# A change to a kernel

A Trainium2 kernel in raw Bass. Each change is traced through the code before it is run; then its result is given, and at the end why.

## The inputs

From the reference program:

~~~python
D_MODEL = 1024
BATCH = 1
SEQ = 256
DEPTH = 2
HEAD_DIM = 64
HEADS_PER_GROUP = 4
GROUP_WIDTH = HEADS_PER_GROUP * HEAD_DIM
N_MIXERS = 4
D_MIX = N_MIXERS * GROUP_WIDTH
MLA_Q_RANK = 192
MLA_KV_RANK = 128
MLA_NOPE_DIM = HEAD_DIM
MLA_ROPE_DIM = 32
MLA_V_DIM = HEAD_DIM
ROPE_THETA = 10000.0
Q_BLOCK = 128
MOBA_BLOCK = 256
MOBA_TOPK = 3
MOBA_Q_CHUNK = 32
CONV_WIDTH = 31
NUM_BUCKETS = 32
MAX_DISTANCE = 1024
NORM_EPS = 1e-6
COLS_MLA = MLA_Q_RANK + MLA_KV_RANK + MLA_ROPE_DIM
COLS_SB = 3 * GROUP_WIDTH
COLS_MOBA = 3 * GROUP_WIDTH
COLS_CONV = 2 * GROUP_WIDTH
COLS_GATE = D_MIX
D_IN_PROJ = COLS_MLA + COLS_SB + COLS_MOBA + COLS_CONV + COLS_GATE
SPLITS = [COLS_MLA, COLS_MLA + COLS_SB, COLS_MLA + COLS_SB + COLS_MOBA,
          COLS_MLA + COLS_SB + COLS_MOBA + COLS_CONV]
CHUNK = 64
N_MIXERS_2 = 2
GLA_HEADS = 4
GLA_DK = D_MODEL // 2
GLA_DV = D_MODEL
GLA_DK_HEAD = GLA_DK // GLA_HEADS
GLA_DV_HEAD = GLA_DV // GLA_HEADS
GLA_GATE_RANK = 16
MAX_REL = 128
def setup_inputs(seed=0):
    out = dict(first_inputs(seed))
    for name, value in second_inputs(seed + 1).items():
        if name != "x":
            out[name + "_2"] = value
    return out
def setup_inputs(seed=0):
    import zlib
    import numpy as np
    out = dict(_drawn_inputs(seed))
    spreads = {}
    factors = {'mla_q_norm_g': 5.222,
     'mla_kv_norm_g': 2.984,
     'conv_ln_b': 3.386,
     'gla_b_gk_2': 7.111,
     'gla_g_norm_2': 23.59,
     'att_b_in_2': 7.52,
     'att_rel_bias_2': 5.903}
    for name, (base, spread) in spreads.items():
        noise = np.random.default_rng([zlib.crc32(name.encode()), seed]).standard_normal(out[name].shape)
        drawn = base * np.exp(spread * noise) if base else spread * noise
        out[name] = __import__('jax').numpy.asarray(drawn.astype(out[name].dtype))
    for name, factor in factors.items():
        out[name] = (out[name] * factor).astype(out[name].dtype)
    return out
~~~

## The kernel

This version passes the check below. Parts that the changes do not touch are left out, as marked.

~~~python
from contextlib import ExitStack
import math
import concourse.bass as bass
from concourse import mybir
import numpy as np
F32 = mybir.dt.float32
U32 = mybir.dt.uint32
I32 = mybir.dt.int32
ALU = mybir.AluOpType
ACT = mybir.ActivationFunctionType
P = 128
S = 256
NT = S // P
D = 1024
KC = D // P
DEPTH = 2
EPS = 1e-6
ROOT_GUESS = 0x5F3759DF
H = 4
HD = 64
QR, KVR, RD = 192, 128, 32
MLA_IN = QR + KVR + RD
QD = HD + RD
# ... lines 24 to 28 left out
NEG = -3.0e38
UNIT = 2048
SLOTS = 6
W1 = 18
A1 = 12
U1 = W1 + A1
T1 = U1 // SLOTS
ORDER = "wwwawwawwawawawa" "wawawawa" "wwawwa"
W_AT = [n for n, c in enumerate(ORDER) if c == "w"]
A_AT = [n for n, c in enumerate(ORDER) if c == "a"]
assert (len(W_AT), len(A_AT)) == (W1, A1)
(U_MLA0, U_MLA1, U_CA, U_CG, U_BQ, U_BK, U_V0, U_V1, U_CQ, U_CK, U_G0, U_G1, U_G2, U_G3,
 U_O0, U_O1, U_O2, U_O3) = W_AT
U_GATE = (U_G0, U_G1, U_G2, U_G3)
C_PRE, C_QG, C_KVG, C_DWW, C_DWB, C_LNG, C_LNB, C_PWB = 0, 8, 10, 11, 73, 75, 77, 79
NCOL = 81
M_UQ, M_UKV, M_PW = 0, 768, 1280
NSMALL = 1792
# ... lines 47 to 56 left out
B_ADA, B_LNG, B_LNB, B_GN, B_QK = 0, 64, 88, 112, 120
# ... lines 58 to 60 left out
NG = 16 + AG
N_GLA = DEPTH * U1
# ... lines 63 to 65 left out
SEVEN = GROUPS - 1
GW_AT = [w + w // 2 for w in range(12)] + [NG - 4 + w for w in range(4)]
GA_AT = [3 * a + 2 for a in range(6)] + [18 + a for a in range(AG - 6)]
ADA_1 = [N_GLA + n for n in GA_AT] + [N_FF0 + 3 + 3 * g for g in range(SEVEN - 1)] + [N_FF0 + 2 + 3 * (SEVEN - 1)]
# ... lines 70 to 74 left out
        self.sem, self.per = sem, per
    def at(self, layer, k):
        return layer * self.per + k if self.per else k
class Chain:
    def __init__(self, eng, sem):
        self.eng, self.sem, self.n = eng, sem, 0
    def do(self, ins):
        ins.then_inc(self.sem, 1)
        self.n += 1
    def pass_waits(self):
        self.eng.sem_inc(self.sem, 1)
        self.n += 1
    def sync(self, back=0):
        self.eng.wait_ge(self.sem, self.n - back)
def build(nc, x, units, cols, small, post_g, consts, onehot, rel_bias, ccol, crow_in, colb_in, ada_rows,
          ln_rows, low_in, gk_in, att_line, v_row, out):
    with ExitStack() as ctx:
        def sb(name, shape, dt=F32):
            return ctx.enter_context(nc.sbuf_tensor(name, shape, dt))
        def sem(name):
            return ctx.enter_context(nc.semaphore(name))
        def event(name, per):
            return Event(sem(name), per)
# ... lines 98 to 105 stand in the diff
        ZB = ((G[2], 0, 512), (G[3], 512, 512), (A[0], 1024, 256), (A[1], 1280, 256))
        ZPOS = (0, 2, 1, 3)
        zeros = sb("zeros", [P, 512], mybir.dt.bfloat16)
        raw = sb("raw", [P, SLOTS, UNIT])
        xt = sb("xt", [P, NT, D])
        xs = sb("xs", [P, NT, D])
        hT = sb("hT", [P, KC, S])
        gateT = sb("gateT", [P, KC, S])
        yT = sb("yT", [P, KC, S])
        ada = sb("ada", [P, 2 * D])
        acc = sb("acc", [P, DEPTH, 4 * KC])
# ... lines 117 to 135 left out
        guess = sb("guess", [P, 8], I32)
        nt0 = sb("nt0", [P, 8])
        nt1 = sb("nt1", [P, 8])
        rs = sb("rs", [P, 8])
        probs = sb("probs", [P, 2, 384])
        probsT = sb("probsT", [P, 2, 384])
        mx = sb("mx", [P, 2, 2])
        nm = sb("nm", [P, 2, 2])
        rsum = sb("rsum", [P, 2, 2])
        rinv = sb("rinv", [P, 2, 2])
        bst = sb("bst", [P, NT, 12])
# ... lines 147 to 153 stand in the diff
        wgk = sb("wgk", [17, GLA])
        arena = sb("arena", [P, ARENA])
        def views(offset=0):
            at = [offset]
            def view(*dims):
                n = math.prod(dims)
                assert at[0] + n <= ARENA, "the arena is full"
                v = arena[:, at[0]:at[0] + n]
                at[0] += n
                names = "abcd"[:len(dims)]
                if len(dims) == 1:
                    return v
                return v.rearrange(f"p ({' '.join(names)}) -> p {' '.join(names)}", **dict(zip(names, dims)))
            return view
# ... lines 168 to 170 left out
        gb = view1(D)
# ... lines 172 to 176 left out
        kn = view1(NT, H, QD)
        va = view1(NT, H, HD)
        qT = view1(H, S)
        kT = view1(H, S)
        rt = view1(4, NT, H, 16)
        qkB = view1(2, 2, S)
        qkC = view1(2, 2, S)
        vBC = view1(NT, 2 * GW)
        spl = view1(1536)
        lbeta = view1(1536)
        nl = view1(1536)
        th = view1(2, S)
        xg = view1(2, TAPS - 1 + S)
        cacc = view1(2, S)
# ... lines 191 to 196 stand in the diff
        shsc = view2(4 * KC)
        ucoef = view2(4, 2, KC)
        ytmp = view2(NT, D)
        stay = 3 * D + 2 * D + 4 * KC + 8 * KC + NT * D
        view3 = views(stay)
# ... lines 202 to 226 left out
        used = [sem(f"used{i}") for i in range(SLOTS)]
# ... lines 228 to 231 left out
        layer_in, sm_in, gb_in = event("layer_in", 16), event("sm_in", 16), event("gb_in", 16)
        act_step, dve_step = sem("act_step"), sem("dve_step")
# ... lines 234 to 265 left out
        ptp_ready, pt_ready, pv_ready = (event(n, 8) for n in ("ptp_ready", "pt_ready", "pv_ready"))
        osb_ready = event("osb_ready", 1)
        y_ready = event("y_ready", 5)
        conv_ready = event("conv_ready", 2)
# ... lines 270 to 282 stand in the diff
        us_act, us_dve = event("us_act", 3 * KC // 2), event("us_dve", KC // 2)
        xn_ready, xu_ready = event("xn_ready", 2), event("xu_ready", 1)
# ... lines 285 to 311 left out
        mix_tsum = four(flat(xs))
        MIX_SUMS = [four(flat((ytmp, gateT)[u % 2])) for u in range(7)]
# ... lines 314 to 318 left out
        MIX_OUT += [[gateT[:, 2 * u + c].rearrange("p (t n) -> p t n", t=NT) for c in range(2)] for u in range(2)]
        mix_tmp = [b[:, 0:384].rearrange("p (i n) -> p i n", i=3) for b in (
            ken.rearrange("p t h d -> p (t h d)"), cum.rearrange("p h s -> p (h s)"))]
        msum_ready, mtsum_ready, mix_drained = (sem(n) for n in ("msum_ready", "mtsum_ready", "mix_drained"))
# ... lines 323 to 337 stand in the diff
        def _(sp):
            sp.dma_start(cact[:], ccol).then_inc(ccol_in, 16)
# ... lines 340 to 342 left out
            for s in range(SLOTS):
                sp.dma_start(raw[:, s, :], units[s, :, :]).then_inc(landed[s], 16)
# ... lines 345 to 348 left out
            with sp.Fori(1, N_UNITS // SLOTS) as i:
                for s in range(SLOTS):
                    sp.wait_ge(used[s], i)
                    sp.dma_start(raw[:, s, :], units[i * SLOTS + s, :, :]).then_inc(landed[s], 16)
# ... lines 353 to 357 left out
        def _(pool):
# ... lines 359 to 361 left out
            pool.memset(eps_x[:], EPS).then_inc(eps_ready, 1)
# ... lines 363 to 447 left out
            pool.wait_ge(gate_used.sem, 4)
# ... lines 449 to 454 left out
        def _(act):
            ch = Chain(act, act_step)
            def head_exp(h0, j, scale):
                b = j % 2
                act.wait_ge(nm_ready.sem, h0 + j + 1)
                ch.do(act.activation(probs[:, b, 0:P], probs[:, b, 0:P], ACT.Exp, scale=scale,
                                     bias=nm[:, b, 0:1], accum_out=rsum[:, b, 0:1]))
                act.activation(probs[:, b, P:384], probs[:, b, P:384], ACT.Exp, scale=scale,
                               bias=nm[:, b, 1:2], accum_out=rsum[:, b, 1:2]).then_inc(exp_ready.sem, 1)
            def head_copy(h0, j, banks, again=False):
                b = j % 2
                act.wait_ge(ptp_ready.sem, h0 + j + 1)
                if j >= 2 or again:
                    act.wait_ge(pv_ready.sem, h0 + j - 1)
                act.activation(probsT[:, b, :], banks[b][:, 0:384], ACT.Copy).then_inc(pt_ready.sem, 1)
# ... lines 470 to 473 left out
            def x_square(l, t):
                act.wait_ge(x_new.sem, x_new.at(l, t + 1))
                ch.do(act.activation(nl[:, 0:D], xt[:, t, :], ACT.Square, accum_out=ssx[:, t:t + 1]))
                ch.sync()
# ... lines 478 to 488 stand in the diff
                    for i in range(4):
                        c = 4 * q + i
                        act.activation(hT[:, c, t * P:(t + 1) * P], HB[t][q][:, i * P:(i + 1) * P], ACT.Copy,
                                       scale=pre[:, l, c:c + 1]).then_inc(ht_act.sem, 1)
            def root_of(s, t):
# ... lines 494 to 500 stand in the diff
                        c = 4 * q + i
                        act.activation(hT[:, c, t * P:(t + 1) * P], banks[q][:, i * P:(i + 1) * P], ACT.Identity,
                                       scale=ucoef[:, s, 0, c:c + 1], bias=ucoef[:, s, 1, c:c + 1]).then_inc(us_act.sem, 1)
# ... lines 504 to 506 left out
            act.wait_ge(pre_in, 16 * DEPTH)
            layer_input(0, 0)
            for l in range(DEPTH):
# ... lines 510 to 512 left out
                wait_used(act, T1 * l, U_MLA1)
                for t in range(NT):
                    act.activation(mu[:, t, :], A[t][:, 0:MLA_IN], ACT.Copy).then_inc(mu_ready.sem, 1)
                act.wait_ge(mu_ready.sem, mu_ready.at(l, 2))
                for t in range(NT):
                    ch.do(act.activation(cn[:, t, 0:QR], mu[:, t, 0:QR], ACT.Square, accum_out=ss[:, t:t + 1]))
                    last = act.activation(cn[:, t, QR:], mu[:, t, QR:QR + KVR], ACT.Square,
                                          accum_out=ss[:, 2 + t:3 + t])
# ... lines 521 to 523 left out
                wait_used(act, T1 * l, U_CG)
                act.activation(th[:].rearrange("p c s -> p (c s)"), G[1][:], ACT.Tanh, scale=0.5).then_inc(th_ready.sem, 1)
                if l == 0:
                    act.wait_ge(crow_landed, 16)
                    act.activation(lbeta[:, 0:D], crow[:], ACT.Tanh, scale=0.5).then_inc(crow_tanh, 1)
                wait_used(act, T1 * l, U_BQ)
                act.activation(qkB[:, 0], G[2][:], ACT.Copy, scale=HD_SCALE).then_inc(qk_ready.sem, 1)
# ... lines 531 to 533 left out
                act.activation(cT[0:64, 1, :], A[3][0:64, 0:S], ACT.Copy,
                               scale=col[0:64, C_QG + 1:C_QG + 2]).then_inc(ct_ready.sem, 1)
# ... lines 536 to 707 left out
        def _(dve):
# ... lines 709 to 750 left out
            def ada_unit(l, a):
                n = l * U1 + A_AT[a]
                if a < 4:
                    row_unit(n, l * U1 + A_AT[a - 1], a, ada[:, l * D:(l + 1) * D])
                else:
                    column_unit(n, acc[:, 0, 16 * l + 2 * (a - 4):16 * l + 2 * (a - 4) + 2])
# ... lines 757 to 777 left out
            def rotate(src, cs, sn, shape_h):
                lo, hi = (src[..., 0:16], src[..., 16:32])
                tmp = [rt[:, i, :, 0:shape_h, :] if shape_h > 1 else rt[:, i, :, 0, :] for i in range(4)]
# ... lines 781 to 784 left out
            def head_max(h0, j, banks, bias, scale, again=False):
# ... lines 786 to 790 left out
                ch.do(dve.tensor_tensor_reduce(out=probs[:, b, 0:P], in0=banks[b][:, 0:P], in1=bias[:, P:2 * P],
                                               scale=1.0, scalar=NEG, op0=ALU.add, op1=ALU.max,
                                               accum_out=mx[:, b, 0:1]))
                ch.do(dve.tensor_tensor_reduce(out=probs[:, b, P:384], in0=banks[b][:, P:384], in1=bias,
                                               scale=1.0, scalar=NEG, op0=ALU.add, op1=ALU.max,
                                               accum_out=mx[:, b, 1:2]))
                ch.sync()
                dve.tensor_scalar(nm[:, b, :], mx[:, b, :], -scale, None, ALU.mult).then_inc(nm_ready.sem, 1)
            def head_norm(h0, j):
                b = j % 2
                dve.wait_ge(exp_ready.sem, h0 + j + 1)
                ch.do(dve.reciprocal(rinv[:, b, :], rsum[:, b, :]))
                ch.sync()
# ... lines 804 to 833 stand in the diff
                ch.sync()
                ch.do(dve.tensor_scalar(rst[:, c], err[:, c], 1.5, inv[:, c], ALU.add, ALU.mult))
# ... lines 836 to 852 stand in the diff
                x_scale(0, t)
            dve.wait_ge(pre_in, 16 * DEPTH)
            for l in range(DEPTH):
# ... lines 856 to 870 left out
                dve.tensor_scalar(ms[:, 2:4], ss[:, 2:4], 1.0 / KVR, EPS, ALU.mult, ALU.add).then_inc(ms_ready.sem, 1)
                inv_root(2 * l + 1, 4)
                for t in range(NT):
                    dve.tensor_scalar(cn[:, t, 0:QR], mu[:, t, 0:QR], rs[:, t:t + 1], None, ALU.mult).then_inc(cn_ready.sem, 1)
# ... lines 875 to 877 left out
                tmp = rotate(kr, rope[:, :, 0, :], rope[:, :, 1, :], 1)
                for i, op in enumerate((ALU.subtract, ALU.add)):
                    dve.tensor_tensor(kn[:, :, :, HD + 16 * i:HD + 16 * (i + 1)],
                                      tmp[2 * i].unsqueeze(2).to_broadcast([P, NT, H, 16]),
                                      tmp[2 * i + 1].unsqueeze(2).to_broadcast([P, NT, H, 16]), op).then_inc(rope_ready.sem, 1)
# ... lines 883 to 898 left out
                tmp = rotate(qr, cs, sn, H)
# ... lines 900 to 905 left out
                ada_unit(l, 4)
                dve.wait_ge(spl_ready.sem, spl_ready.at(l, 1))
                for b, c0, w in ZB:
                    c = slice(c0, c0 + w)
                    ch.do(dve.scalar_tensor_tensor(lbeta[:, c], b[:, 0:w], 0.0, spl[:, c], ALU.min, ALU.subtract))
                    ch.do(dve.scalar_tensor_tensor(nl[:, c], b[:, 0:w], 0.0, spl[:, c], ALU.max, ALU.add))
                ch.sync()
                for i in range(3):
                    v = (nl[:, 512 * i:512 * (i + 1)].rearrange("p (h q) -> p h q", h=2)[:, :, 0:P] if i < 2
                         else nl[:, 1024:1536].rearrange("p (h q) -> p h q", h=H))
# ... lines 916 to 921 stand in the diff
                    dve.tensor_tensor(lbeta[:, c], b[:], lbeta[:, c], ALU.add).then_inc(lbs_ready.sem, 1)
                def scores_max(j):
                    head_max(8 * l, j, (A[1], A[2]), causal if j < H else moba_bias[:, j - H, :],
                             MLA_SCALE if j < H else 1.0)
                def gate(g):
                    c = slice(2 * g, 2 * g + 2)
                    x = G[1][:].rearrange("p (c s) -> p c s", c=2)
                    dve.wait_ge(gate_tanh.sem, gate_tanh.at(l, g + 1))
                    if g < 3:
                        dve.scalar_tensor_tensor(gateT[:, c, :], th[:], 1.0, x, ALU.add, ALU.mult).then_inc(silu_ready.sem, 1)
                    else:
                        ch.do(dve.tensor_scalar(th[:], th[:], 0.5, 0.5, ALU.mult, ALU.add))
                        ch.sync()
                        dve.tensor_tensor(gateT[:, c, :], th[:], x, ALU.mult).then_inc(silu_ready.sem, 1)
                def gated(k, b):
                    dve.wait_ge(silu_ready.sem, silu_ready.at(l, k // 2 + 1))
                    dve.scalar_tensor_tensor(yT[:, k:k + 2, :], gateT[:, k:k + 2, :], 0.5,
                                             b[:].rearrange("p (c s) -> p c s", c=2), ALU.mult,
                                             ALU.mult).then_inc(y_ready.sem, 1)
# ... lines 941 to 945 left out
                v0 = spl[:, 0:1024].rearrange("p (h q) -> p h q", h=H)[:, :, 0:P]
                v1 = spl[:, 1024:1536].rearrange("p (h q) -> p h q", h=H)
# ... lines 948 to 950 left out
                for j in range(2 * H):
                    if j % 2 == 0:
                        gate(j // 2)
                        if j == 4:
                            dve.wait_ge(osb_ready.sem, osb_ready.at(l, 1))
                            gated(2, G[3])
# ... lines 957 to 968 stand in the diff
                            ch.do(dve.bn_stats(bst[:, t, 0:6], G[2][:, t * GW:(t + 1) * GW]))
# ... lines 970 to 974 left out
                        dve.tensor_scalar(ms[:, 0:2], bag[:, :, 1], EPS, None, ALU.add).then_inc(ms_ready.sem, 1)
                    if j == 3:
                        inv_root(2 * l + 2, 2)
# ... lines 978 to 999 stand in the diff
                    dve.wait_ge(modr_psum.sem, modr_psum.at(lay, 1 + r // 3))
                    row = gate_row[:, GATE_ROW[lay, g], h * 512:(h + 1) * 512]
                    ins = dve.scalar_tensor_tensor(row, b[:], 1.0, row, ALU.add, ALU.add)
                    if r % 2:
                        ins.then_inc(gate_used.sem, 1)
                    else:
                        ch.do(ins)
            def ada_unit_1(n, idx):
                part, i = idx // 4, idx % 4
                if part in (2, 5):
# ... lines 1010 to 1013 left out
            def stage_tiles(s, b=G[3]):
                dve.wait_ge(tp_ready.sem, tp_ready.at(s, 4))
                for i in range(4):
                    c = 4 + i
                    dve.tensor_scalar(hT[:, c, P:S], b[:, i * P:(i + 1) * P], ucoef[:, s, 0, c:c + 1],
                                      ucoef[:, s, 1, c:c + 1], ALU.mult, ALU.add).then_inc(us_dve.sem, 1)
            def gated(s, t, h, y_wait):
                c = slice(h * 512, (h + 1) * 512)
                y_wait()
                ch.do(dve.tensor_tensor(ytmp[:, t, c], G[2 * h + t][:], gate_row[:, GATE_ROW[s // 2, s % 2], c], ALU.mult))
# ... lines 1024 to 1066 left out
            def last_boundary(y_waits):
                def residual_sum(t):
                    for h in range(2):
# ... lines 1070 to 1072 left out
                        ch.do(dve.tensor_tensor_reduce(out=xt[:, t, c], in0=G[2 * h + t][:], in1=xt[:, t, c], scale=1.0,
                                                       scalar=0.0, op0=ALU.add, op1=ALU.add,
                                                       accum_out=sx[:, 2 * t + h:2 * t + h + 1]))
# ... lines 1076 to 1197 left out
            def half_residual(s, h):
                lay, g = s // 2, s % 2
                c = slice(h * 512, (h + 1) * 512)
                dve.wait_ge(seven_ready.sem, seven_ready.at(lay, 1))
# ... lines 1202 to 1207 left out
            def groups(s, n0, per):
                step, lay = per // 3, s // 2
# ... lines 1210 to 1212 left out
                for g in range(SEVEN - 1):
# ... lines 1214 to 1223 left out
                        x_piece(s - 1, g - 1)
                    if per == 9:
# ... lines 1226 to 1232 stand in the diff
                k = SEVEN % 3
                for c in range(2):
                    dve.wait_ge(relu_ready.sem, relu_ready.at(lay, 2 + c))
                    dve.tensor_tensor(hid[:, k, c], relu[:, c], relu[:, c], ALU.mult).then_inc(hid_ready.sem, 1)
                    half_residual(s, c)
            def mixer_weights(u):
                n = N_GLA + GW_AT[2 + u]
                w = raw[:, n % SLOTS, :].rearrange("p (k n) -> p k n", k=KC)
# ... lines 1241 to 1250 left out
                dve.tensor_tensor(d[:, 3], a[0][1], d[:, 1], ALU.subtract).then_inc(msum_ready, 1)
# ... lines 1252 to 1424 left out
        def _(pe):
# ... lines 1426 to 1433 left out
            def unit_n(turns, n, act_t, banks, half, width=512):
                s = n % SLOTS
                wait_landed(pe, turns, n)
                for t in range(NT):
                    for k in range(4):
                        mm = pe.matmul(banks[t][:, 0:width], act_t[:, 4 * half + k, t * P:(t + 1) * P],
                                       raw[:, s, k * 512:k * 512 + width],
                                       start=(half == 0 and k == 0), stop=(half == 1 and k == 3))
                mm.then_inc(used[s], 1)
# ... lines 1443 to 1455 left out
            def values(h0, j, b, v0, v1):
# ... lines 1457 to 1459 left out
                pe.wait_ge(pt_ready.sem, h0 + j + 1)
                pe.matmul(o[:, c:c + S], v0, probsT[:, j % 2, 0:S], start=True, stop=False)
                pe.matmul(o[:, c + P:c + S], v1, probsT[:, j % 2, S:384], start=False, stop=True).then_inc(pv_ready.sem, 1)
# ... lines 1463 to 1472 left out
            def first_units(l, t):
                for half, u in enumerate((U_MLA0, U_MLA1)):
                    wait_landed(pe, T1 * l, u)
                    for k in range(4):
                        if t == 1 and half == 1:
                            pe.wait_ge(ht_dve.sem, ht_dve.at(l, k + 1))
                        else:
                            pe.wait_ge(ht_act.sem, ht_act.at(l, 8 * t + 4 * half + k + 1))
                        mm = pe.matmul(A[t][:, 0:MLA_IN], hT[:, 4 * half + k, t * P:(t + 1) * P],
                                       raw[:, u % SLOTS, k * 512:k * 512 + MLA_IN],
# ... lines 1483 to 1500 stand in the diff
            for l in range(DEPTH):
                for t in range(NT):
# ... lines 1503 to 1508 left out
                unit_t(T1 * l, U_CA, hT, G[0])
                unit_t(T1 * l, U_CG, hT, G[1])
# ... lines 1511 to 1586 left out
                for j in range(2 * H):
# ... lines 1588 to 1596 left out
                    if j == H + 1:
                        pe.wait_ge(y_ready.sem, y_ready.at(l, 1))
# ... lines 1599 to 1607 left out
                    if j == 2:
                        pe.wait_ge(at_ready.sem, at_ready.at(l, 2))
                        for h in range(H):
# ... lines 1611 to 1615 left out
                            mm = pe.matmul(o[:, c + P:c + S], vBC[:, 1, h * HD:(h + 1) * HD],
                                           spl[:, 1024 + z * P:1024 + (z + 1) * P], start=False, stop=True)
# ... lines 1618 to 1623 left out
                                                  cnat[:, t, c * P:(c + 1) * P], ident)
                        mm.then_inc(cvp_ready.sem, 1)
# ... lines 1626 to 1632 stand in the diff
                    for c in range(2):
# ... lines 1634 to 1642 stand in the diff
                    mm = pe.matmul(b[:], ones, ada[:, c:c + 512], start=True, stop=True)
                    if b is A[3] or b is A[0]:
# ... lines 1645 to 1659 left out
            def unit_tile(s, n, b, t, after=0):
# ... lines 1661 to 1669 left out
                if t == NT - 1:
                    mm.then_inc(used[n % SLOTS], 1)
# ... lines 1672 to 1690 left out
            def up_products(s, n, g, part):
                lay = s // 2
# ... lines 1693 to 1762 left out
            def mixer_unit(u, free=None):
# ... lines 1764 to 1772 left out
                if free is not None:
                    pe.wait_ge(mix_drained, free)
# ... lines 1775 to 1782 left out
                product(6, lambda k: a[:, 3, k], lambda k: hT[:, 4 + k, P:S]).then_inc(used[n % SLOTS], 1)
            for t in range(NT):
                pe.wait_ge(x_new.sem, x_new.at(DEPTH, t + 1))
                transposes(0, t, xt, UB[t])
# ... lines 1787 to 1792 stand in the diff
                wait_tile(0, 1, k)
                mm = pe.matmul(A[1][0:16, 0:S], wlow[:, k, :], hT[:, k, :], start=(k == 0), stop=(k == KC - 1))
            mm.then_inc(lowp_ready, 1)
            pe.wait_ge(low_ready, 1)
            pe.wait_ge(gate_used.sem, 2)
# ... lines 1798 to 2019 left out
def n_unit(w, c0, half, width=512):
# ... lines 2021 to 2023 left out
def ada_unit(w, a):
    return w[2 * (a % 4) * P:(2 * (a % 4) + 2) * P, (a // 4) * D:(a // 4 + 1) * D].reshape(2, P, D).transpose(1, 0, 2).reshape(P, UNIT)
# ... lines 2026 to 2070 left out
    part = [None] * NG
    for n, u in zip(GW_AT + GA_AT, ws + ada1[:AG]):
        part[n] = u
# ... lines 2074 to 2095 left out
    colb = np.concatenate([columns(b_ada[:, [0, 1, 3, 4]].reshape(-1)), columns(ln_g[:3].reshape(-1)),
                           columns(ln_b[:3].reshape(-1)), columns(i["gla_g_norm_2"][0].reshape(-1)),
                           columns(qk.reshape(-1))], 1)
# ... lines 2099 to 2119 left out
~~~

## The check

Each version is built for the chip and then run in the instruction-level simulator with its race detector on. The run must end, and the outputs must be finite and agree with the reference within bounds. A version can fail by a data race, a semaphore race, a deadlock, NaN or inf, wrong values, a read of memory that it has not written, or a refusal by the build. The simulator fills memory that was never written with NaN and refuses most reads of bytes that still belong to an earlier tile.

## Change 1, to the kernel above

~~~diff
--- before.py
+++ after.py
@@ -98,8 +98,6 @@
         psum = ctx.enter_context(nc.psum_tensor("bank", [P, 8 * 512], F32))
         bank = [psum[:, 512 * i:512 * (i + 1)] for i in range(8)]
         G, A = bank[:4], bank[4:]
-        OY = (psum[:, 0:1024], psum[:, 5 * 512:7 * 512])
-        OB = ((G[0], A[1]), (G[1], A[2]))
         HB = ((G[2], G[3]), (G[0], G[1]))
         UB = ((G[0], G[1]), (A[1], A[2]))
         ROWB = ((G[2], G[3], A[3], A[0]), (A[1], A[2], A[3], A[0]))
@@ -147,7 +145,7 @@
         bag = sb("bag", [P, NT, 2])
         eps, eps_x = sb("eps", [P, 1]), sb("eps_x", [P, 1])
         pre = sb("pre", [P, DEPTH, KC])
-        ssx, ssy = sb("ssx", [P, NT]), sb("ssy", [P, NT])
+        ssx, ssy, ybias, yneg = sb("ssx", [P, NT]), sb("ssy", [P, 2 * NT]), sb("ybias", [P, NT]), sb("yneg", [P, NT])
         root, neg, inv, err, rst = (sb(n, [P, NT]) for n in ("root", "neg", "inv", "err", "rst"))
         colb = sb("colb", [P, NCOLB])
         wlow = sb("wlow", [P, KC, 16])
@@ -191,6 +189,18 @@
         zline = view1(H, S)
         cnat = zline[:, 0:2, :]
         zT = zline[:, 2:4, :]
+        flat3 = lambda b: b[:].rearrange("p a b -> p (a b)")
+        flat4 = lambda b: b[:].rearrange("p a b c -> p (a b c)")
+        at = views()
+        at(NCOL + NSMALL + D + H * S)
+        mu_cn, ct_qn = at(NT * MLA_IN + NT * (QR + KVR)), at(3 * S + NT * H * QD)
+        OUT_W = [[lbeta[:, 0:D], nl[:, 0:D], flat3(qT), flat3(kT)],
+                 [flat4(qkB), flat4(qkC), mu_cn[:, 0:D], ct_qn[:, 0:D]]]
+        OUT_D = [[b.rearrange("p (k n) -> p k n", k=2) for b in (
+            [spl[:, S * i:S * (i + 1)] for i in range(4)],
+            [spl[:, D:D + S], spl[:, D + S:D + 2 * S]] + [rt[:].rearrange("p a b c d -> p (a b c d)")[:, S * i:S * (i + 1)]
+                                                          for i in range(2)])[half]] for half in range(2)]
+        OUT_S = [ct_qn[:, D:D + 512], flat4(kn)[:, 0:512], flat3(th), flat4(va)]
         view2 = views()
         gate_row = view2(3, D)
         ln_row = view2(2, D)
@@ -270,13 +280,13 @@
         cvp_ready = event("cvp_ready", 3)
         cnat_ready = event("cnat_ready", 2)
         z_conv = event("z_conv", 2)
-        o_ready, osq_ready, sso_ready = event("o_ready", 1), event("osq_ready", 2), event("sso_ready", 2)
+        osq_ready, sso_ready = event("osq_ready", 4), event("sso_ready", 2)
         zeros_ready, low_ones, att_zero = sem("zeros_ready"), sem("low_ones"), sem("att_zero")
         colb_ready, gla_in, row_in, lnrow_in, line2_in = (sem(n) for n in (
             "colb_ready", "gla_in", "row_in", "lnrow_in", "line2_in"))
         tb_ready = sem("tb_ready")
         modr_psum = event("modr_psum", 2)
-        modc_used, coef_ready, gate_used = event("modc_used", 1), event("coef_ready", 1), event("gate_used", 2)
+        modc_used, coef_ready, gate_used = event("modc_used", 2), event("coef_ready", 2), event("gate_used", 2)
         tp_ready = event("tp_ready", 4)
         y_part, eps_ready = sem("y_part"), sem("eps_ready")
         var_ready, root_ready = event("var_ready", NT), event("root_ready", NT)
@@ -323,15 +333,14 @@
         w_gated, sum_ready, dev_ready = (sem(n) for n in ("w_gated", "sum_ready", "dev_ready"))
         sx, nmean = sb("sx", [P, 2 * NT]), sb("nmean", [P, NT])
         dump = tsum.rearrange("p i k n -> p (i k n)")[:, 0:D]
+        ow_ready, oi_ready, op_ready, ob_ready = (event(*e) for e in (
+            ("ow_ready", 8), ("oi_ready", 2), ("op_ready", 7), ("ob_ready", 4)))
+        OUT_BLOCKS = ((0, 0), (0, 1), (1, 1), (1, 0))
+        out_block = [gateT[:].rearrange("p a b -> p (a b)")[:, 512 * i:512 * (i + 1)] for i in range(4)]
         def wait_landed(eng, turns, n):
             eng.wait_ge(landed[n % SLOTS], 16 * (turns + n // SLOTS + 1))
         def wait_used(eng, turns, n):
             eng.wait_ge(used[n % SLOTS], turns + n // SLOTS + 1)
-        def wait_output(eng, l, t):
-            if t == 0:
-                eng.wait_ge(o_ready.sem, o_ready.at(l, 1))
-            else:
-                wait_used(eng, T1 * l, U_O3)
         N_UNITS = units.shape[0]
         block = ctx.enter_context(nc.Block())
         @block.sync
@@ -478,11 +487,16 @@
                 act.activation(root[:, t:t + 1], ssx[:, t:t + 1], ACT.Sqrt, scale=1.0 / D,
                                bias=eps_x[:]).then_inc(ss_ready.sem, 1)
             def y_square(l, t):
-                wait_output(act, l, t)
-                act.activation(nl[:, 0:D], OY[t], ACT.Square, accum_out=ssy[:, t:t + 1]).then_inc(osq_ready.sem, 1)
-                act.wait_ge(osq_ready.sem, osq_ready.at(l, t + 1))
-                act.activation(root[:, t:t + 1], ssy[:, t:t + 1], ACT.Sqrt, scale=1.0 / D,
-                               bias=eps_x[:]).then_inc(sso_ready.sem, 1)
+                for i in range(2):
+                    k = 2 * t + i
+                    act.wait_ge(ob_ready.sem, ob_ready.at(l, k + 1))
+                    act.activation(nl[:, 0:512], out_block[k], ACT.Square, accum_out=ssy[:, k:k + 1]).then_inc(osq_ready.sem, 1)
+                    act.wait_ge(osq_ready.sem, osq_ready.at(l, k + 1))
+                    if i == 0:
+                        ch.do(act.activation(ybias[:, t:t + 1], ssy[:, k:k + 1], ACT.Identity, scale=1.0 / D, bias=eps_x[:]))
+                ch.sync()
+                act.activation(root[:, t:t + 1], ssy[:, k:k + 1], ACT.Sqrt, scale=1.0 / D,
+                               bias=ybias[:, t:t + 1]).then_inc(sso_ready.sem, 1)
             def layer_input(l, t):
                 for q in range(2 - t):
                     act.wait_ge(htp_ready.sem, htp_ready.at(l, 2 * t + q + 1))
@@ -494,7 +508,7 @@
                 act.wait_ge(var_ready.sem, var_ready.at(s, t + 1))
                 act.activation(root[:, t:t + 1], bag[:, t, 1:2], ACT.Sqrt, bias=eps[:]).then_inc(root_ready.sem, 1)
             def input_tile(s, t, banks):
-                act.wait_ge(coef_ready.sem, coef_ready.at(s // 2, 1))
+                act.wait_ge(coef_ready.sem, coef_ready.at(s // 2, s % 2 + 1))
                 for q in range(2 - t):
                     act.wait_ge(tp_ready.sem, tp_ready.at(s, 2 * t + q + 1))
                     for i in range(4):
@@ -804,30 +818,29 @@
                 ch.do(dve.tensor_scalar(probs[:, b, 0:P], probs[:, b, 0:P], rinv[:, b, 0:1], None, ALU.mult))
                 dve.tensor_scalar(probs[:, b, P:384], probs[:, b, P:384], rinv[:, b, 1:2], None,
                                   ALU.mult).then_inc(pn_ready.sem, 1)
-            def coefficients(lay):
-                wait_used(dve, 0, (U1 + A_AT[A1 - 1], ADA_1[19])[lay])
+            def coefficients(s):
+                lay, i = s // 2, s % 2
+                c = slice(16 * i, 16 * (i + 1))
+                wait_used(dve, 0, (A_AT[A1 - 1], U1 + A_AT[A1 - 1], ADA_1[19], ADA_1[19])[s])
                 dve.wait_ge(colb_ready, 16)
-                dve.tensor_tensor(shsc[:], acc[:, lay], colb[:, B_ADA + 32 * lay:B_ADA + 32 * (lay + 1)],
+                dve.tensor_tensor(shsc[:, c], acc[:, lay, c], colb[:, B_ADA + 32 * lay + 16 * i:B_ADA + 32 * lay + 16 * (i + 1)],
                                   ALU.add).then_inc(modc_used.sem, 1)
-                dve.wait_ge(modc_used.sem, modc_used.at(lay, 1))
-                for i in range(2):
-                    s = 2 * lay + i
-                    sh, sc = shsc[:, 16 * i:16 * i + 8], shsc[:, 16 * i + 8:16 * i + 16]
-                    if s == 0:
-                        ch.do(dve.tensor_scalar(ucoef[:, s, 0, :], sc, 1.0, None, ALU.add))
-                        ch.do(dve.tensor_scalar(ucoef[:, s, 1, :], sh, 1.0, None, ALU.mult))
-                    else:
-                        g, b = (colb[:, c + 8 * (s - 1):c + 8 * s] for c in (B_LNG, B_LNB))
-                        ch.do(dve.scalar_tensor_tensor(ucoef[:, s, 0, :], sc, 1.0, g, ALU.add, ALU.mult))
-                        tmp = (nt0, nt1)[i]
-                        ch.do(dve.scalar_tensor_tensor(tmp[:], sc, 1.0, b, ALU.add, ALU.mult))
-                        ch.sync()
-                        ch.do(dve.tensor_tensor(ucoef[:, s, 1, :], tmp[:], sh, ALU.add))
+                dve.wait_ge(modc_used.sem, modc_used.at(lay, i + 1))
+                sh, sc = shsc[:, 16 * i:16 * i + 8], shsc[:, 16 * i + 8:16 * i + 16]
+                if s == 0:
+                    ch.do(dve.tensor_scalar(ucoef[:, s, 0, :], sc, 1.0, None, ALU.add))
+                    ch.do(dve.tensor_scalar(ucoef[:, s, 1, :], sh, 1.0, None, ALU.mult))
+                else:
+                    g, b = (colb[:, c + 8 * (s - 1):c + 8 * s] for c in (B_LNG, B_LNB))
+                    ch.do(dve.scalar_tensor_tensor(ucoef[:, s, 0, :], sc, 1.0, g, ALU.add, ALU.mult))
+                    tmp = (nt0, nt1)[i]
+                    ch.do(dve.scalar_tensor_tensor(tmp[:], sc, 1.0, b, ALU.add, ALU.mult))
+                    ch.sync()
+                    ch.do(dve.tensor_tensor(ucoef[:, s, 1, :], tmp[:], sh, ALU.add))
                 ch.sync()
                 dve.sem_inc(coef_ready.sem, 1)
-            def root_of(t, ssq):
+            def root_of(t):
                 c = slice(t, t + 1)
-                ch.do(dve.tensor_scalar(neg[:, c], ssq[:, c], -0.5 / D, -0.5 * EPS, ALU.mult, ALU.add))
                 ch.do(dve.reciprocal(inv[:, c], root[:, c]))
                 ch.sync()
                 ch.do(dve.tensor_scalar(err[:, c], inv[:, c], inv[:, c], neg[:, c], ALU.mult, ALU.mult))
@@ -836,17 +849,55 @@
                 ch.sync()
             def x_scale(l, t):
                 dve.wait_ge(ss_ready.sem, ss_ready.at(l, t + 1))
-                root_of(t, ssx)
+                ch.do(dve.tensor_scalar(neg[:, t:t + 1], ssx[:, t:t + 1], -0.5 / D, -0.5 * EPS, ALU.mult, ALU.add))
+                root_of(t)
                 dve.tensor_scalar(xs[:, t, :], xt[:, t, :], rst[:, t:t + 1], None, ALU.mult).then_inc(xs_ready.sem, 1)
+            def y_block(l, k):
+                t, h = OUT_BLOCKS[k]
+                c = slice(512 * h, 512 * (h + 1))
+                dve.wait_ge(ob_ready.sem, ob_ready.at(l, k + 1))
+                dve.wait_ge(gb_in.sem, gb_in.at(l, 16))
+                ch.do(dve.tensor_tensor(xs[:, t, c], out_block[k], gb[:, c], ALU.mult))
             def y_norm(l, t):
-                wait_output(dve, l, t)
-                dve.wait_ge(gb_in.sem, gb_in.at(l, 16))
-                dve.wait_ge(osq_ready.sem, osq_ready.at(l, t + 1))
-                ch.do(dve.tensor_tensor(xs[:, t, :], OY[t], gb[:], ALU.mult))
+                dve.wait_ge(osq_ready.sem, osq_ready.at(l, 2 * t + 1))
+                ch.do(dve.tensor_scalar(yneg[:, t:t + 1], ssy[:, 2 * t:2 * t + 1], -0.5 / D, -0.5 * EPS, ALU.mult, ALU.add))
                 dve.wait_ge(sso_ready.sem, sso_ready.at(l, t + 1))
-                root_of(t, ssy)
+                ch.sync()
+                ch.do(dve.tensor_scalar(neg[:, t:t + 1], ssy[:, 2 * t + 1:2 * t + 2], -0.5 / D, yneg[:, t:t + 1], ALU.mult,
+                                        ALU.add))
+                root_of(t)
                 dve.scalar_tensor_tensor(xt[:, t, :], xs[:, t, :], rst[:, t:t + 1], xt[:, t, :], ALU.mult,
                                          ALU.add).then_inc(x_new.sem, 1)
+            def out_weights(l, half, part):
+                u, w = (U_O0, U_O2)[half], OUT_W[half]
+                b = [[raw[:, (u + h) % SLOTS, k * D:(k + 1) * D] for h in range(2)] for k in range(2)]
+                if part == 0:
+                    ch.do(dve.tensor_tensor(w[0], b[0][1], b[0][0], ALU.subtract))
+                    ch.sync()
+                    ch.do(dve.tensor_tensor(w[1], b[1][1], w[0], ALU.subtract))
+                    ch.sync()
+                    dve.tensor_tensor(w[3], w[1], b[1][0], ALU.subtract).then_inc(ow_ready.sem, 3)
+                else:
+                    dve.tensor_tensor(w[2], b[1][1], b[0][1], ALU.subtract).then_inc(ow_ready.sem, 1)
+            def out_inputs(l, half):
+                d = OUT_D[half]
+                a = [[yT[:, 4 * half + 2 * k:4 * half + 2 * k + 2, t * P:(t + 1) * P] for k in range(2)] for t in range(NT)]
+                ch.do(dve.tensor_tensor(d[0], a[1][0], a[1][1], ALU.add))
+                ch.do(dve.tensor_tensor(d[2], a[0][0], a[1][0], ALU.subtract))
+                ch.sync(1)
+                ch.do(dve.tensor_tensor(d[1], d[0], a[0][0], ALU.subtract))
+                ch.sync()
+                dve.tensor_tensor(d[3], a[0][1], d[1], ALU.subtract).then_inc(oi_ready.sem, 1)
+            def out_sum(l, k, dst, a, b):
+                dve.wait_ge(op_ready.sem, op_ready.at(l, k))
+                if b is None:
+                    ch.do(dve.tensor_copy(dst, a))
+                else:
+                    ch.do(dve.tensor_tensor(dst, a, b, ALU.add))
+                ch.sync()
+            def out_told(l, k, i, a, b, op=ALU.add):
+                dve.wait_ge(op_ready.sem, op_ready.at(l, k))
+                dve.tensor_tensor(out_block[i], a, b, op).then_inc(ob_ready.sem, 1)
             dve.memset(xg[:, :, 0:TAPS - 1], 0.0).then_inc(x_new.sem, 2)
             for t in range(NT):
                 dve.wait_ge(x_in[t], 16)
@@ -916,6 +967,7 @@
                     nh = 2 if i < 2 else H
                     dve.tensor_tensor(v, v, keep.unsqueeze(1).to_broadcast([P, nh, P]), ALU.mult).then_inc(nl_ready.sem, 1)
                 ada_unit(l, 5)
+                ada_unit(l, 6)
                 for i, b in enumerate((G[2], G[3], A[0])):
                     c = slice(512 * i, 512 * (i + 1))
                     dve.wait_ge(sfx_ready.sem, sfx_ready.at(l, i + 1))
@@ -957,12 +1009,20 @@
                         if j == 6:
                             dve.wait_ge(pv_ready.sem, pv_ready.at(l, H))
                             gated(0, G[0])
+                            dve.wait_ge(y_ready.sem, y_ready.at(l, 2))
+                            out_inputs(l, 0)
+                            out_weights(l, 0, 1)
                         if j + 2 < 2 * H:
                             scores_max(j + 2)
                             scores_max(j + 3)
                             head_norm(8 * l, j + 2)
                             head_norm(8 * l, j + 3)
-                        ada_unit(l, 6 + j // 2)
+                        if j < 6:
+                            ada_unit(l, 7 + j // 2)
+                        if j == 4:
+                            for u in (U_O0, U_O1):
+                                wait_landed(dve, T1 * l, u)
+                            out_weights(l, 0, 0)
                     if j == 1:
                         dve.wait_ge(cvp_ready.sem, cvp_ready.at(l, 1))
                         for t in range(NT):
@@ -978,22 +1038,45 @@
                         for t in range(NT):
                             dve.tensor_scalar(cnat[:, t, :], G[2][:, t * GW:(t + 1) * GW], bag[:, t, 0:1],
                                               rs[:, t:t + 1], ALU.subtract, ALU.mult).then_inc(cnat_ready.sem, 1)
+                dve.wait_ge(pv_ready.sem, pv_ready.at(l, 2 * H))
+                gated(4, G[3])
                 dve.wait_ge(silu_ready.sem, silu_ready.at(l, 4))
                 dve.wait_ge(cvp_ready.sem, cvp_ready.at(l, 3))
                 for c in range(2):
                     dve.scalar_tensor_tensor(yT[:, 6 + c, :], G[2][:, c * S:(c + 1) * S],
                                              col[:, C_PWB + c:C_PWB + c + 1], gateT[:, 6 + c, :],
                                              ALU.add, ALU.mult).then_inc(y_ready.sem, 1)
-                dve.wait_ge(pv_ready.sem, pv_ready.at(l, 2 * H))
-                gated(4, G[3])
-                ada_unit(l, 10)
-                ada_unit(l, 11)
+                dve.wait_ge(y_ready.sem, y_ready.at(l, 5))
+                out_inputs(l, 1)
+                for u in (U_O2, U_O3):
+                    wait_landed(dve, T1 * l, u)
+                out_weights(l, 1, 0)
+                out_weights(l, 1, 1)
                 if l == DEPTH - 1:
                     coefficients(0)
-                for t in range(NT):
-                    y_norm(l, t)
-                    if l < DEPTH - 1:
-                        x_scale(l + 1, t)
+                ada_unit(l, 10)
+                s0, s1, s2, s3 = OUT_S
+                out_sum(l, 1, s0, A[3][:], None)
+                out_told(l, 2, 0, s0, G[0][:])
+                y_block(l, 0)
+                out_sum(l, 3, s1, s0, A[0][:])
+                out_sum(l, 4, s3, s1, A[2][:])
+                out_told(l, 5, 1, s3, G[1][:])
+                y_block(l, 1)
+                ada_unit(l, 11)
+                y_norm(l, 0)
+                out_sum(l, 6, s2, s1, G[2][:])
+                out_told(l, 6, 2, s2, A[2][:])
+                y_block(l, 2)
+                if l < DEPTH - 1:
+                    x_scale(l + 1, 0)
+                out_told(l, 7, 3, s2, A[1][:], ALU.subtract)
+                y_block(l, 3)
+                if l == DEPTH - 1:
+                    coefficients(1)
+                y_norm(l, 1)
+                if l < DEPTH - 1:
+                    x_scale(l + 1, 1)
             def gate_rows(lay):
                 dve.wait_ge(row_in, 16 * (lay + 1))
                 for r, (g, h, b) in enumerate(zip((0, 0, 1, 1), (0, 1, 0, 1), ROWB[lay])):
@@ -1226,7 +1309,8 @@
                         ada_unit_1(ADA_1[AG + g], AG + g)
                 if per == 9:
                     ada_unit_1(ADA_1[AG + SEVEN - 1], AG + SEVEN - 1)
-                    coefficients(1)
+                    coefficients(2)
+                    coefficients(3)
                 dve.wait_ge(gate_used.sem, gate_used.at(lay, 2))
                 dve.wait_ge(xu_ready.sem, xu_ready.at(s - 1, 1))
                 seven_sums(n)
@@ -1483,18 +1567,22 @@
                                        start=(half == 0 and k == 0), stop=(half == 1 and k == 3))
                     if t == NT - 1:
                         mm.then_inc(used[u % SLOTS], 1)
-            def last_units(l):
-                for u in (U_O2, U_O3):
-                    wait_landed(pe, T1 * l, u)
-                for t in range(NT):
-                    for i, u in enumerate((U_O2, U_O3)):
-                        for k in range(4):
-                            mm = pe.matmul(OB[i][t][:], yT[:, 4 + k, t * P:(t + 1) * P],
-                                           raw[:, u % SLOTS, k * 512:(k + 1) * 512], start=False, stop=(k == 3))
-                        if t == 1:
-                            mm.then_inc(used[u % SLOTS], 1)
-                        elif i == 1:
-                            mm.then_inc(o_ready.sem, 1)
+            OUT_BANKS = (A[3], G[0], G[1], A[1], A[2], A[0], G[2])
+            def out_product(l, half, j, free=None):
+                u, d, w = (U_O0, U_O2)[half], OUT_D[half], OUT_W[half]
+                a = [[[yT[:, 4 * half + 2 * k + c, t * P:(t + 1) * P] for c in range(2)] for k in range(2)] for t in range(NT)]
+                b = [[[raw[:, (u + h) % SLOTS, (2 * k + c) * 512:(2 * k + c + 1) * 512] for c in range(2)]
+                      for h in range(2)] for k in range(2)]
+                x, y = ((a[0][0], b[0][0]), (a[0][1], b[1][0]), (d[3], b[1][1]), (a[1][1], w[3]), (d[0], w[0]),
+                        (d[1], w[1]), (d[2], w[2]))[j]
+                for c in range(2):
+                    mm = pe.matmul(OUT_BANKS[j][:], x[c] if isinstance(x, list) else x[:, c],
+                                   y[c] if isinstance(y, list) else y[:, 512 * c:512 * (c + 1)],
+                                   start=half == 0 and c == 0, stop=half == 1 and c == 1)
+                    if c == 0 and free is not None:
+                        mm.then_inc(used[free % SLOTS], 1)
+                if half == 1:
+                    mm.then_inc(op_ready.sem, 1)
             pe.wait_ge(zeros_ready, 1)
             zero_work(16)
             pe.wait_ge(ident_in, 16)
@@ -1626,7 +1714,11 @@
                 pe.wait_ge(y_ready.sem, y_ready.at(l, 2))
                 pe.wait_ge(silu_ready.sem, silu_ready.at(l, 4))
                 pe.wait_ge(nm_ready.sem, nm_ready.at(l, 8))
-                unit_n(T1 * l, U_O0, yT, OB[0], 0)
+                pe.wait_ge(pt_ready.sem, pt_ready.at(l, 2 * H))
+                for u in (U_O0, U_O1):
+                    wait_landed(pe, T1 * l, u)
+                out_product(l, 0, 0)
+                out_product(l, 0, 1)
                 head_values(2 * H - 1)
                 pe.wait_ge(z_conv.sem, z_conv.at(l, 2))
                 for e in range(2):
@@ -1634,9 +1726,26 @@
                         mm = pe.matmul(G[2][:, e * S:(e + 1) * S], sm[:, M_PW + c * GW + e * P:M_PW + c * GW + (e + 1) * P],
                                        zT[:, c, :], start=(c == 0), stop=(c == 1))
                 mm.then_inc(cvp_ready.sem, 1)
-                unit_n(T1 * l, U_O1, yT, OB[1], 0)
+                pe.wait_ge(oi_ready.sem, oi_ready.at(l, 1))
+                pe.wait_ge(ow_ready.sem, ow_ready.at(l, 3))
+                out_product(l, 0, 5, U_O0)
+                out_product(l, 0, 4)
+                out_product(l, 0, 2)
                 pe.wait_ge(y_ready.sem, y_ready.at(l, 5))
-                last_units(l)
+                for u in (U_O2, U_O3):
+                    wait_landed(pe, T1 * l, u)
+                pe.wait_ge(ow_ready.sem, ow_ready.at(l, 4))
+                out_product(l, 1, 0, U_O1)
+                out_product(l, 1, 1)
+                pe.wait_ge(oi_ready.sem, oi_ready.at(l, 2))
+                pe.wait_ge(ow_ready.sem, ow_ready.at(l, 8))
+                out_product(l, 1, 5, U_O2)
+                out_product(l, 1, 4)
+                out_product(l, 1, 2)
+                out_product(l, 0, 6, U_O3)
+                out_product(l, 1, 6)
+                out_product(l, 0, 3)
+                out_product(l, 1, 3)
             def modulation(lay):
                 wait_used(pe, 0, (U1 + A_AT[3], ADA_1[23])[lay])
                 for b, c in zip(ROWB[lay], (0, 512, D, D + 512)):
@@ -1787,6 +1896,7 @@
                 for w in range(2):
                     unit_tile(0, N_GLA + GW_AT[w], G[w], t, 3 + 4 * w if t == 0 else 0)
                 if t == 0:
+                    pe.wait_ge(ob_ready.sem, ob_ready.at(DEPTH - 1, 3))
                     modulation(0)
             pe.wait_ge(gla_in, 32)
             for k in range(KC):
~~~

### Trace

1. The hunks, in order.
- OY and OB are removed.
- ssy grows to [P,4]; ybias and yneg are new.
- OUT_W, OUT_D and OUT_S alias arena regions.
- Event widths change: osq_ready 4, modc_used 2, coef_ready 2. o_ready is gone.
- ow/oi/op/ob_ready and out_block (over gateT) are new; wait_output goes.
- y_square works per block, and input_tile waits per s.
- coefficients is split per s, and root_of no longer forms neg.
- y_block, out_weights, out_inputs, out_sum and out_told are added, and y_norm is rewritten.
- ada_unit(6) moves earlier, and the other ada units and gated(4) shift.
- PE gets out_product over seven banks, with a new wait before modulation(0).

2. Algebra. d0=a10+a11, d1=d0-a00, d2=a00-a10, d3=a01-d1. w0=b01-b00, w1=b11-w0, w2=b11-b01, w3=w1-b10. Products go to A3, G0, G1, A1, A2, A0, G2. Block 0 = A3+G0 = C00. s1=A3+A0; s3=s1+A2; block 1 = s3+G1 = C01. s2=s1+G2; block 2 = s2+A2 = C11; block 3 = s2-A1 = C10. OUT_BLOCKS ((0,0),(0,1),(1,1),(1,0)) matches, and each identity is Winograd's.

3. Weight layout. ORDER gives U_O0..U_O3 = 24, 25, 27, 28, so `(u + h) % SLOTS` gives slots 0,1 and 3,4. The old code put O0/O2 in the first column half and O1/O3 in the second, with yT chunks 0-3 and 4-7. `(2 * k + c) * 512` agrees, and w slices of D=1024 split into two 512s.

4. op_ready order. PE half-1 products run 0,1,5,4,2,6,3, raising counts 1 to 7. DVE reads A3 at 1, G0 at 2, A0 at 3, A2 at 4, G1 at 5, G2 at 6, A1 at 7. Every half-0 product precedes its half-1 partner; start is on half 0 c=0 only. One open group per bank, so no has_written clearing hits another group; the Trainium skill's PSUM page clears a whole bank per first matmul, and G2's convolution result has been read by y_ready 5 before product (0,6).

5. Could PE overwrite a bank still being read? A3 and G0 are written after y_ready 2 (gated(0, G[0]) done), silu_ready 4 (G1's last reader), nm_ready 8 (A1, A2 scores) and the new pt_ready 8. head_copy reads the probability banks before pt_ready, so if those are A0 and A3 they are covered. G3 is not an output bank.

6. Slot frees. `out_product(l, 0, 5, U_O0)` increments on its first matmul. Products 0 and 1 of half 0 precede it, and matmuls complete in program order. DVE reads of O0 finish under ow_ready 3, which PE has waited for. O1 is freed after ow_ready 4 and product 2; O2 after 8 and products 0,1; O3 at (0,6) after product (1,2). All four hold. ow counts per layer: 3+1+3+1=8.

7. Load deadlock. At j==4 DVE waits for units 24 and 25, which need units up to 19 used. Unit 18 is G1, implied by gate(1); unit 19 is ada 7, done at j=0. O2/O3 need up to 22: ada 8 is 21, and G3 is implied by gate(3). ada 9 (23) needs 17, which is ada 6. The moved ada 6 needs unit 10 (U_V1) used before lbs; the PE lines for U_V1 are left out, so that order is not settled here.

8. PE/DVE cycle at the layer end. PE issues products 0,1, head_values(7), then the convolution. DVE's gated(4) waits pv_ready 8, then cvp_ready 3, and reaches y_ready 5. Its out_inputs(1) and out_weights(1) wait on loads only. PE's oi 2 and ow 8 follow. No cycle appears. pt_ready 8 was already needed by head_values(7), with only a unit product between, so it adds none.

9. Alias sizes and lifetimes, half 0. d is spl[0:1024]; PE's last spl read precedes osb_ready, which DVE waited for at j=4. lbeta and nl are dead after the same chain. kT is written at j==4 and qT at j==6, while scores of heads 0-3 were consumed by j=0. Fine.

10. Half 1. spl[1024:1536] and rt (512) hold d; qkB and qkC hold 1024 each, after head 7's scores. mu_cn is 704+640=1344 and ct_qn 768+768=1536, so w3 plus s0 fits exactly. Their base is the stated offset; whether mu, cn, cT and qn lie there depends on view lines left out, and the five missing after gb fit it. With that base, mu_cn is 3921..5265 and w2 ends at 4945. shsc at 5120 and ucoef at 5152..5216 sit above w2 and below ct_qn at 5265, so coefficients(0) before the products finish damages nothing.

11. Does the gate_row/ln_row load hit gb or w2? The issuing lines are left out. gb was already read late by the old y_norm, so a correct issuer waits past that; nothing printed shows a violation.

12. Norm. y_square: block k squared into ssy[k]; ybias = ssy/D+eps, then ch.sync, then Sqrt with that bias. osq_ready is waited at k+1 each time, so nl reuse is ordered. PE's read of nl (half-0 product 5) precedes op_ready 2, hence ob_ready 1. In y_norm, ch.sync follows yneg and precedes neg; root_of's first sync covers neg and inv. y_block's xs writes are covered too. One PSUM operand per out_told is legal.

13. Could ACT and DVE lock at x_scale(l+1,0)? It waits ss_ready before block 3 is told. If ACT ran y_square(l,1) before x_square(l+1,0), it would hang; ACT's call order is left out. The per-tile form makes the benign order the plausible one, though this stays open.

14. Reuse by the next stage. For layer 1, HB[0] holds G2, last read before x_scale(1,0); A[1] is read before x_scale(1,1). For the second block, UB[0]=G0,G1 come after x_new, and modulation(0) writes G2,G3,A3,A0 after ob_ready 7, past all their reads. UB[1]=A1,A2 waits the second x_new.

15. Coefficients. s=0 uses acc[0:16], filled in layer 0; s=1 waits U1+29, after ada_unit(1,11). coef_ready reaches 1,2,3,4 and input_tile waits s//2*2+s%2+1. SBUF growth is a few dozen bytes; the total cannot be formed.

16. No printed line yields a fault. The riskiest new accesses are DVE's raw reads beside PE's early frees, closed by ow_ready before each free, and the A3/A0 writes, guarded by pt_ready 8. Remaining doubt lies in ACT's order and U_V1's place. The forecast is a pass.

Verdict before the run: it passes the check (chance of passing: 75 in 100).

### Result

The version passed the check.

## Why change 1 passed

A near version failed with a data race:

~~~text
PsumBankConflict: PSUM bank conflict (core 0): PE WRITE(bank) and the earlier DVE READ(bank) both use PSUM bank 2, partitions 0-31, and nothing orders them: the earlier instruction is DVE instruction #587 and engine PE is only synchronized with DVE instructions through #586.
Prior Instruction I-2038 : DVE TensorTensor wait:S[op_ready]>=13 out=[dt.float32@arena_set+18321:[[21104, 128], [1, 512]]] in=[dt.float32@arena_set+6801:[[21104, 128], [1, 512]], dt.float32@bank_set+1024:[[4096, 128], [1, 512]]] op=AluOpType.add  update:S[dve_step]++1
[cut]
~~~

From that version to this one:

~~~diff
--- before.py
+++ after.py
@@ -1897,4 +1897,5 @@
                     unit_tile(0, N_GLA + GW_AT[w], G[w], t, 3 + 4 * w if t == 0 else 0)
                 if t == 0:
+                    pe.wait_ge(ob_ready.sem, ob_ready.at(DEPTH - 1, 3))
                     modulation(0)
             pe.wait_ge(gla_in, 32)
~~~

The likeliest break is PSUM bank `G[2]` at the end of the last layer. The rule comes from the message and the PSUM page: two engines' accesses to one bank and quadrant must be ordered.

DVE now evacuates in pieces. It issues `y_norm(l, 0)`, whose last instruction raises `x_new`, and only afterwards `out_sum(l, 6, s2, s1, G[2][:])`. PE enters the second block after `x_new.at(DEPTH, 1)`. Its `modulation(0)` writes `ROWB[0]`, which starts with `G[2]`. `x_new` therefore says nothing about the later `G[2]` read.

The near version shows this. I-2038 waits for `op_ready` 13 (7 + 6) and reads bank 2. Its operand at arena 6801 is `kn`, so it is that `out_sum`, DVE #587, and PE is synchronized only through #586.

The added line waits for `ob_ready.at(DEPTH - 1, 3)` = 4 + 3 = 7. The seventh increment is on `out_told(l, 6, 2, ...)`, issued after the `ch.sync()` inside `out_sum`, so the `G[2]` read has completed. `A[3]` and `A[0]` were read earlier still. `A[2]` and `A[1]` are not in `ROWB[0]`. PE writes them through `UB[1]` after the second `x_new`.

On a chip. No chip run of this version is shown, and a pass in the simulator leaves that open.

The trace in hindsight. The forecast was right. Step 14 decided it: it names `modulation(0)`, its banks and `ob_ready` 7, though step 16 ranks other accesses as riskier. Steps 7, 11 and 13 left doubts on unprinted lines (`U_V1`'s place, the `gate_row`/`ln_row` loads, ACT's call order); the pass shows no failure from them in the simulator. Steps 5 and 9 also lean on unprinted transposes, early scores and `spl` reads. Step 10 took the base 3921 from the stated offset, and that mu, cn, cT and qn lie there was a guess about unseen views. The message supports it: 3921 + 1344 + 1536 = 6801, where I-2038 reads `kn`, and the printed sizes from there put `th` at 18321, its output.

To carry over. When one whole evacuation is split so that a tile's ready signal is raised before the last bank is read, check each bank the next phase writes against the last read of that bank, and find a wait that shows that read has completed, such as one on an increment issued after it has.
